# A change to a kernel

A Trainium2 kernel in raw Bass. Each change is traced through the code before it is run; then its result is given, and at the end why.

## The inputs

From the reference program:

~~~python
D_MODEL = 1024
BATCH = 1
SEQ = 256
DEPTH = 1
HA_HEADS = 8
HA_DK = 128
HA_DV = 128
CHUNK = 64
LRU_WIDTH = 1024
LRU_HEADS = 4
LRU_BLOCK = LRU_WIDTH // LRU_HEADS
CONV_WIDTH = 4
RG_C = 8.0
N_EXPERTS = 32
TOP_K = 4
D_FF = 1024
SWIGLU_LIMIT = 7.0
SWIGLU_ALPHA = 1.702
EPS = 1e-5
_IN_SIZES = (HA_HEADS * HA_DK, HA_HEADS * HA_DK, HA_HEADS * HA_DV, HA_HEADS * HA_DV,
             LRU_WIDTH, LRU_WIDTH, D_MODEL, D_MODEL)
IN_COLS = sum(_IN_SIZES)
kernel_name = "hgrn2_rglru_gated_merge_moe_block"
_drawn_inputs = setup_inputs
def setup_inputs(seed: int = 0) -> dict:
    key = jax.random.key(seed)
    ks = jax.random.split(key, 24)
    f32 = jnp.float32
    HK = HA_HEADS * HA_DK
    HV = HA_HEADS * HA_DV
    def nrm(k, shape, scale):
        return jax.random.normal(k, shape, f32) * scale
    a0 = jax.random.uniform(ks[11], (DEPTH, LRU_WIDTH), f32, 0.9, 0.999)
    s0 = a0 ** (1.0 / RG_C)
    lru_lambda = jnp.log(s0) - jnp.log1p(-s0)
    return {
        "x": nrm(ks[0], (BATCH, SEQ, D_MODEL), 1.0),
        "norm_mix": 1.0 + nrm(ks[1], (DEPTH, D_MODEL), 0.02),
        "w_in": nrm(ks[2], (DEPTH, D_MODEL, IN_COLS), D_MODEL ** -0.5),
        "lb_raw": nrm(ks[3], (DEPTH + 1, HK), 0.1),
        "gn_w": 1.0 + nrm(ks[4], (DEPTH, HV), 0.02),
        "conv_w": nrm(ks[5], (DEPTH, CONV_WIDTH, LRU_WIDTH), CONV_WIDTH ** -0.5),
        "conv_b": nrm(ks[6], (DEPTH, LRU_WIDTH), 0.01),
        "w_rg_a": nrm(ks[7], (DEPTH, LRU_HEADS, LRU_BLOCK, LRU_BLOCK), LRU_BLOCK ** -0.5),
        "b_rg_a": nrm(ks[8], (DEPTH, LRU_WIDTH), 0.01),
        "w_rg_x": nrm(ks[9], (DEPTH, LRU_HEADS, LRU_BLOCK, LRU_BLOCK), LRU_BLOCK ** -0.5),
        "b_rg_x": nrm(ks[10], (DEPTH, LRU_WIDTH), 0.01),
        "lru_lambda": lru_lambda,
        "w_proj_a": nrm(ks[12], (DEPTH, HV, D_MODEL), HV ** -0.5),
        "w_proj_b": nrm(ks[13], (DEPTH, LRU_WIDTH, D_MODEL), LRU_WIDTH ** -0.5),
        "w_out": nrm(ks[14], (DEPTH, D_MODEL, D_MODEL), D_MODEL ** -0.5),
        "norm_ffn": 1.0 + nrm(ks[15], (DEPTH, D_MODEL), 0.02),
        "w_router": nrm(ks[16], (DEPTH, D_MODEL, N_EXPERTS), D_MODEL ** -0.5),
        "b_router": nrm(ks[17], (DEPTH, N_EXPERTS), 0.01),
        "w_gu": nrm(ks[18], (DEPTH, N_EXPERTS, D_MODEL, 2 * D_FF), D_MODEL ** -0.5),
        "b_gu": nrm(ks[19], (DEPTH, N_EXPERTS, 2 * D_FF), 0.01),
        "w_down": nrm(ks[20], (DEPTH, N_EXPERTS, D_FF, D_MODEL), D_FF ** -0.5),
        "b_down": nrm(ks[21], (DEPTH, N_EXPERTS, D_MODEL), 0.01),
        "norm_final": 1.0 + nrm(ks[22], (D_MODEL,), 0.02),
    }
def setup_inputs(seed=0):
    import zlib
    import numpy as np
    out = dict(_drawn_inputs(seed))
    spreads = {}
    factors = {'lb_raw': 4.677,
     'gn_w': 2.864,
     'b_rg_a': 26.421,
     'b_rg_x': 22.068,
     'b_gu': 8.0,
     'b_down': 8.0,
     'norm_final': 7.979}
    for name, (base, spread) in spreads.items():
        noise = np.random.default_rng([zlib.crc32(name.encode()), seed]).standard_normal(out[name].shape)
        drawn = base * np.exp(spread * noise) if base else spread * noise
        out[name] = __import__('jax').numpy.asarray(drawn.astype(out[name].dtype))
    for name, factor in factors.items():
        out[name] = (out[name] * factor).astype(out[name].dtype)
    return out
~~~

## The kernel

This version passes the check below. Parts that the changes do not touch are left out, as marked.

~~~python
from contextlib import ExitStack
import numpy as np
import concourse.bass as bass
from concourse import mybir
P = 128
D = 1024
T = 256
TA = T // P
KC = D // P
HEADS = 8
CH = 64
NCH = T // CH
LH = 4
LB = 2
NE = 32
TOPK = 4
SLOTS = 64
PASSES = T // SLOTS
LIMIT = 7.0
ALPHA = 1.702
EPS = 1e-5
CONV = 4
RG_C = 8.0
RING = 12
TILE_F = 2048
E_TILES = 12
HG_TILES = 2 * HEADS
LRU_TILES = 3 * LH
MERGE_TILES = 2 * KC
OUT_TILES = 4
MIX_TILES = HG_TILES + LRU_TILES + MERGE_TILES + OUT_TILES
assert MIX_TILES % RING == 0 and E_TILES == RING
C_NMIX, C_NFFN, C_GN, C_CW, C_CB, C_BA, C_BX, C_LAM, C_LB0, C_LB1 = (8 * i for i in (0, 1, 2, 3, 7, 8, 9, 10, 11, 12))
N_VEC = 104
K_ID, K_MEAN, K_RESET, K_IOTA, K_TRI, K_ONE, K_WRAP, K_END = 0, 128, 256, 512, 640, 768, 896, 896 + NE + 1
ORDER = [("qf", h) if i == 0 else ("vg", h) for h in range(HEADS) for i in range(2)]
# ... lines 37 to 43 left out
TILE = {name: t for t, name in enumerate(ORDER)}
def build(nc, x, vecs, consts, causal, mixw, w_router, b_router, w_gu, b_gu, w_down, b_down, norm_final, out):
# ... lines 46 to 48 left out
    ALU = mybir.AluOpType
    ACT = mybir.ActivationFunctionType
    AX = mybir.AxisListType
    ctx = ExitStack()
    with ctx:
        def sb(name, shape, dt=f32):
            return ctx.enter_context(nc.sbuf_tensor(name, shape, dt))
        def sem(name):
            return ctx.enter_context(nc.semaphore(name))
        ring = sb("ring", [P, RING, TILE_F])
        cst = sb("cst", [P, K_END])
        causal_m = sb("causal_m", [P, P], i32)
# ... lines 61 to 64 left out
        reset_m = cst[:, K_RESET:K_RESET + T]
# ... lines 66 to 70 left out
        xn = sb("xn", [P, TA, D])
        hT = sb("hT", [P, KC, T])
        oA = sb("oA", [P, KC, T])
        oB = sb("oB", [P, KC, T])
        merged = sb("merged", [P, KC, T])
        ss = sb("ss", [P, 8])
        PSB = [ctx.enter_context(nc.psum_tensor(f"psb{i}", [P, 512], f32)) for i in range(8)]
        full = [sem(f"ring_full{i}") for i in range(RING)]
        tile_done = sem("tile_done")
        x_in = [sem(f"x_in{a}") for a in range(TA)]
        small_in = sem("small_in")
        causal_in = sem("causal_in")
        late_in = sem("late_in")
        out_done = sem("out_done")
        def slot_of(t):
            return t % RING
# ... lines 87 to 89 left out
        xn_ready = sem("xn_ready")
# ... lines 91 to 95 left out
        sigq_ready, sigf_ready, sigg_ready = sem("sigq_ready"), sem("sigf_ready"), sem("sigg_ready")
        qs_ready = sem("qs_ready")
        f_ready = sem("f_ready")
        lnf_ready = sem("lnf_ready")
        bcum_ready = sem("bcum_ready")
        exps_ready = sem("exps_ready")
        kq_ready = sem("kq_ready")
        v_ready = sem("v_ready")
        gs_ready = sem("gs_ready")
        st1_done = sem("st1_done")
        sc_ready = sem("sc_ready")
        st2_done = sem("st2_done")
        state_ready = sem("state_ready")
        o_done = sem("o_done")
        osq_ready = sem("osq_ready")
        o_copied = sem("o_copied")
        ms_done = sem("ms_done")
        r_ready = sem("r_ready")
        oA_ready = sem("oA_ready")
        xb_copied = sem("xb_copied")
        xc_ready = sem("xc_ready")
        rsig_ready = sem("rsig_ready")
        tanh_ready = sem("tanh_ready")
        w_ready = sem("w_ready")
        decay_ready = sem("decay_ready")
        mult_ready = sem("mult_ready")
        gsq_ready = sem("gsq_ready")
# ... lines 123 to 126 left out
        m_ready = sem("m_ready")
        x1_ready = sem("x1_ready")
        yo_done = sem("yo_done")
# ... lines 130 to 133 left out
        mask_ready = sem("mask_ready")
# ... lines 135 to 156 left out
        scr = {}
# ... lines 158 to 162 left out
        q_in, k_in, k_dec = sb("q_in", [P, T]), sb("k_in", [P, T]), sb("k_dec", [P, T])
        gs = [sb(f"gs{i}", [P, T]) for i in range(2)]
        o_sb = [sb(f"o_sb{i}", [P, T]) for i in range(2)]
        v_sb = [sb(f"v_sb{i}", [P, TA, P]) for i in range(2)]
        decs = [sb(f"decs{i}", [P, NCH]) for i in range(2)]
        kdT = sb("kdT", [P, TA, P])
        sc_sb = sb("sc_sb", [P, TA, P])
        S_sb = sb("S_sb", [P, NCH - 1, P])
        dv = sb("dv", [P, 96])
        LBV, OML, C8, NC8, Y8, T0, T1, T2, T3, T4 = (8 * i for i in range(10))
        xpad = sb("xpad", [P, LB, T + CONV - 1])
        xc = sb("xc", [P, LB, T])
        LR = [sb(f"lr{i}", [P, LB, T]) for i in range(8)]
        wr = sb("wr", [P, KC, NE])
        br = sb("br", [P, NE])
# ... lines 178 to 180 left out
        lg = sb("lg", [P, TA, NE])
# ... lines 182 to 202 left out
        ysb = LR[3][:, :, :].rearrange("p b n -> p (b n)")
        def v1(c):
            return vec[:, c:c + 1]
        def d1(c):
            return dv[:, c:c + 1]
# ... lines 208 to 218 left out
            def load_expert(it, e):
                for i in range(E_TILES):
                    sp.wait_ge(tile_done, it * E_TILES + (MIX_TILES - RING + i + 1))
                    src = (w_gu[e, i] if i < KC else
                           w_down[e, 2 * P * (i - KC):2 * P * (i - KC + 1), :].rearrange("(b p) n -> p b n", p=P))
                    dst = ring[:, i, :] if i < KC else ring[:, i, :].rearrange("p (b n) -> p b n", b=2)
                    sp.dma_start(dst, src).then_inc(full[i], 16)
# ... lines 226 to 238 left out
        def _(pool):
            pool.dma_start(causal_m[:, :], causal).then_inc(causal_in, 16)
            pool.dma_start(wr[:, :, :], w_router).then_inc(late_in, 16)
            pool.dma_start(br[:, :], b_router).then_inc(late_in, 16)
            pool.wait_ge(tile_done, MIX_TILES - OUT_TILES)
            pool.dma_start(ysb, b_down).then_inc(late_in, 16)
            pool.dma_start(nfin, norm_final).then_inc(late_in, 16)
            pool.dma_start(bgu, b_gu).then_inc(late_in, 16)
        @block.tensor
        def _(pe):
            def arrived(t):
                pe.wait_ge(full[slot_of(t)], 16 * (t // RING + 1))
            def wblk(t, b, k):
                o = b * D + k * P
                return ring[:, slot_of(t), o:o + P]
            def transposes(a, bank0):
                for kb in range(2):
                    for k4 in range(4):
                        k = 4 * kb + k4
                        last = nc.tensor.transpose(PSB[bank0 + kb][:, k4 * P:(k4 + 1) * P], xn[:, a, k * P:(k + 1) * P],
                                                   ident)
                    last.then_inc(xT_done, 1)
# ... lines 261 to 264 left out
            def proj_T(bank, col, t, b, rhs):
                for k in range(KC):
                    last = nc.tensor.matmul(PSB[bank][:, col:col + T], wblk(t, b, k), rhs[:, k, :],
                                            start=(k == 0), stop=(k == KC - 1))
                return last
# ... lines 270 to 343 left out
            def two_blocks(bank, t):
                arrived(t)
                proj_T(bank, 0, t, 0, hT)
                proj_T(bank, T, t, 1, hT).then_inc(tile_done, 1)
            for n in range(LH):
                bk, nbk = 4 * (n % 2), 4 * ((n + 1) % 2)
# ... lines 350 to 367 left out
                for g in range(2):
                    for j in range(LB):
                        for i in range(LB):
                            o = g * 512 + i * T + j * P
                            last = nc.tensor.matmul(PSB[bk + 2 + g][:, j * T:(j + 1) * T], ring[:, slot_of(t), o:o + P],
                                                    xc[:, i, :], start=(i == 0), stop=(i == LB - 1))
                last.then_inc(tile_done, 1)
                if n + 1 < LH:
                    if n >= 1:
                        pe.wait_ge(oB_ready, n)
                    two_blocks(nbk + 1, TILE["gate", n + 1])
            pe.wait_ge(oA_ready, HEADS)
            pe.wait_ge(oB_ready, LH - 1)
            for m in range(KC):
                t = TILE["mgate", m]
                bk = 2 * (m % 2)
                if m >= 2:
                    pe.wait_ge(m_ready, m - 1)
                two_blocks(bk, t)
                arrived(t + 1)
                proj_T(bk + 1, 0, t + 1, 0, oA)
                if m == 0:
                    pe.wait_ge(oB_ready, LH)
                proj_T(bk + 1, T, t + 1, 1, oB).then_inc(tile_done, 1)
            pe.wait_ge(m_ready, KC)
            for a in range(TA):
                for i in range(OUT_TILES):
                    t = TILE["out", i]
                    if a == 0:
                        arrived(t)
                    for k2 in range(2):
                        k = 2 * i + k2
                        for n2 in range(2):
                            o = k2 * D + n2 * 512
                            last = nc.tensor.matmul(PSB[2 * a + n2][:, :], merged[:, k, a * P:(a + 1) * P],
                                                    ring[:, slot_of(t), o:o + 512], start=(k == 0), stop=(k == KC - 1))
                    if a == 0 and i == OUT_TILES - 1:
                        last.then_inc(yo_done, 1)
                    elif a == TA - 1:
                        last.then_inc(tile_done, 1)
            pe.wait_ge(late_in, 80)
            for a in range(TA):
                pe.wait_ge(xn_ready, TA + a + 1)
                transposes(a, 4)
                pe.wait_ge(hT_ready, 2 * (TA + a + 1))
                if a == 1:
                    pe.wait_ge(mask_ready, 1)
                for k in range(KC):
                    last = nc.tensor.matmul(PSB[6][:, a * NE:(a + 1) * NE], hT[:, k, a * P:(a + 1) * P], wr[:, k, :],
                                            start=(k == 0), stop=(k == KC - 1))
                last.then_inc(lg_done, 1)
            pe.wait_ge(mask_ready, 2)
            nc.tensor.matmul(PSB[7][:, 0:NE], tri_m, mask[:, 0, :], start=True, stop=True)
            nc.tensor.matmul(PSB[7][:, NE:2 * NE], ones_m, mask[:, 0, :], start=True, stop=False)
            nc.tensor.matmul(PSB[7][:, NE:2 * NE], tri_m, mask[:, 1, :], start=False, stop=True)
            nc.tensor.matmul(PSB[7][:, 2 * NE:3 * NE], ones_m, mask[:, 0, :], start=True, stop=False)
            nc.tensor.matmul(PSB[7][:, 2 * NE:3 * NE], ones_m, mask[:, 1, :], start=False, stop=True).then_inc(rank_done, 1)
            def gather(it):
                pe.wait_ge(sel_ready, it + 1)
                for k in range(KC):
                    for a in range(TA):
                        last = nc.tensor.matmul(PSB[7][:, k * SLOTS:(k + 1) * SLOTS], xn[:, a, k * P:(k + 1) * P],
                                                sel[:, a, :], start=(a == 0), stop=(a == TA - 1))
                last.then_inc(gath_done, 1)
            def scatter(last_one=False):
                for a in range(TA):
                    for n2 in range(2):
                        r = n2 * SLOTS
                        last = nc.tensor.matmul(PSB[2 * a + n2][:, :], gT[r:r + SLOTS, a * P:(a + 1) * P],
                                                ysb[r:r + SLOTS, :], start=False, stop=False, skip_group_check=True)
                    if last_one:
                        last.then_inc(moe_done, 1)
                return last
# ... lines 441 to 500 left out
        def _(act):
            step = [0]
            def link(ins):
                step[0] += 1
                ins.then_inc(act_step, 1)
                act.wait_ge(act_step, step[0])
            def ln_exp_tables():
                nc.scalar.preload_act_table_set("natural_log_exp_and_others")
            def rstd(src, c, junk):
                link(nc.scalar.activation(junk, src, ACT.Square, accum_out=ss[:, c:c + 1]))
                link(nc.scalar.activation(ss[:, c:c + 1], ss[:, c:c + 1], ACT.Ln, scale=1.0 / D, bias=eps_t[:, :]))
                return nc.scalar.activation(ss[:, c:c + 1], ss[:, c:c + 1], ACT.Exp, scale=-0.5)
# ... lines 513 to 520 left out
            S = scr
# ... lines 522 to 567 left out
            XSQ, ARG, SIG, RS, IG, AD, TH, W = LR
            def copy_branch(n):
                act.wait_ge(tile_done, TILE["xb", n] + 1)
                if n >= 1:
                    act.wait_ge(xc_ready, n)
                nc.scalar.activation(xpad[:, :, CONV - 1:], PSB[4 * (n % 2)][:, :].rearrange("p (b n) -> p b n", b=LB),
                                     ACT.Copy).then_inc(xb_copied, 1)
            copy_branch(0)
            for n in range(LH):
                bk = 4 * (n % 2)
                act.wait_ge(tile_done, TILE["gate", n] + 1)
                if n >= 1:
                    act.wait_ge(oB_ready, n)
                nc.scalar.activation(XSQ[:, :, :], PSB[bk + 1][:, :].rearrange("p (b n) -> p b n", b=LB),
                                     ACT.Square).then_inc(gsq_ready, 1)
                if n + 1 < LH:
                    copy_branch(n + 1)
                act.wait_ge(tile_done, TILE["rg", n] + 1)
                for g, (dst, bc) in enumerate(((RS, C_BA), (IG, C_BX))):
                    for j in range(LB):
# ... lines 588 to 594 left out
                act.wait_ge(garg_ready, n + 1)
                nc.scalar.activation(SIG[:, :, :], ARG[:, :, :], ACT.Sigmoid, scale=1.5957691216057308).then_inc(gsig_ready, 1)
                ln_exp_tables()
                for j in range(LB):
                    last = nc.scalar.activation(AD[:, j, :], RS[:, j, :], ACT.Exp, scale=d1(C8 + LB * n + j))
                last.then_inc(decay_ready, 1)
                act.wait_ge(w_ready, n + 1)
                link(nc.scalar.activation(W[:, :, :], W[:, :, :], ACT.Ln))
                nc.scalar.activation(W[:, :, :], W[:, :, :], ACT.Exp, scale=0.5).then_inc(mult_ready, 1)
            for m in range(KC):
                act.wait_ge(tile_done, TILE["mgate", m] + 1)
                if m >= 2:
                    act.wait_ge(m_ready, m - 1)
                nc.scalar.activation(msig[m % 2], PSB[2 * (m % 2)][:, :], ACT.Sigmoid).then_inc(msig_ready, 1)
            ln_exp_tables()
            for a in range(TA):
                act.wait_ge(x1_ready, 2 * a + 2)
                rstd(xn[:, a, :], 2 + a, junk).then_inc(ssq_ready, 1)
            for a in range(TA):
                act.wait_ge(negmax_ready, a + 1)
                nc.scalar.activation(e4[:, a, 0:TOPK], top[:, a, 0:TOPK], ACT.Exp, bias=e4[:, a, 4:5],
                                     accum_out=e4[:, a, 5:6]).then_inc(e4_ready, 1)
            act.wait_ge(gT_done, 1)
            nc.scalar.activation(gT[:, :], PSB[6][:, 0:T], ACT.Copy).then_inc(gT_ready, 1)
            def expert(it):
                act.wait_ge(glu_ready, it + 1)
                act.wait_ge(act_ready, it + 1)
                nc.scalar.activation(sg[:, :], glu[:, :], ACT.Sigmoid, scale=ALPHA).then_inc(sig_ready, 1)
                act.wait_ge(gT_done, it + 2)
                nc.scalar.activation(gT[:, :], PSB[6][:, 0:T], ACT.Copy).then_inc(gT_ready, 1)
                act.wait_ge(tile_done, it * E_TILES + (MIX_TILES + E_TILES))
                nc.scalar.activation(ysb[:, :], PSB[6][:, :], ACT.Copy).then_inc(y_ready, 1)
            with act.Fori(0, NE) as e:
# ... lines 628 to 635 left out
            for a in range(TA):
                act.wait_ge(x2_ready, 2 * a + 2)
                rstd(x_t[:, a, :], 4 + a, xn[:, a, :]).then_inc(frs_ready, 1)
        @block.vector
        def _(dve):
            V = nc.vector
            chain = {"sem": dve_step, "n": 0}
            def link(ins):
                chain["n"] += 1
                ins.then_inc(chain["sem"], 1)
                dve.wait_ge(chain["sem"], chain["n"])
# ... lines 647 to 650 left out
            link(V.memset(ranks[:, :, PASSES * NE:], -1.0))
            V.memset(gates[:, :, PASSES * NE:], 0.0).then_inc(vec_ready, 1)
            dve.wait_ge(small_in, 32)
            lam = vec[:, C_LAM:C_LAM + 8]
            c8 = lambda c: dv[:, c:c + 8]
            link(V.tensor_scalar(c8(T0), lam, -1.0, None, ALU.mult))
            link(V.tensor_tensor(c8(Y8), lam, c8(T0), ALU.max))
            V.tensor_tensor(c8(LBV), vec[:, C_LB0:C_LB0 + 8], vec[:, C_LB1:C_LB1 + 8], ALU.subtract).then_inc(vec_ready, 1)
            def normed(src, c, a):
                dve.wait_ge(ssq_ready, c + a + 1)
                V.tensor_scalar(xn[:, a, :], src[:, a, :], ss[:, c + a:c + a + 1], None, ALU.mult).then_inc(xn_ready, 1)
            def fill_hT(a, bank0, c_norm, count):
                for kb in range(2):
                    dve.wait_ge(xT_done, count + kb + 1)
                    w = vec[:, c_norm + 4 * kb:c_norm + 4 * kb + 4].unsqueeze(2).to_broadcast([P, 4, P])
                    V.tensor_tensor(hT[:, 4 * kb:4 * kb + 4, a * P:(a + 1) * P],
                                    PSB[bank0 + kb][:, :].rearrange("p (k t) -> p k t", k=4), w, ALU.mult).then_inc(hT_ready, 1)
# ... lines 668 to 672 left out
            link(V.tensor_scalar(c8(LBV), c8(LBV), 1.0, None, ALU.add))
            link(V.reciprocal(c8(LBV), c8(LBV)))
            link(V.tensor_scalar(c8(OML), c8(LBV), -1.0, 1.0, ALU.mult, ALU.add))
            dve.wait_ge(causal_in, 16)
            S = scr
            for h in range(HEADS + 2):
                p, pp = h - 1, h - 2
# ... lines 680 to 683 left out
                    V.tensor_tensor(gs[p % 2][:, :], PSB[3][:, 0:T], S["sigg"][:, :], ALU.mult).then_inc(gs_ready, 1)
# ... lines 685 to 688 left out
                    V.tensor_tensor(S["qs"][:, :], PSB[0][:, 0:T], S["sigq"][:, :], ALU.mult).then_inc(qs_ready, 1)
# ... lines 690 to 696 left out
                if h < HEADS:
                    dve.wait_ge(sigf_ready, h + 1)
                    if h >= 1:
                        dve.wait_ge(lnf_ready, h)
                    V.tensor_scalar(S["f"][:, :], S["sigf"][:, :], d1(OML + h), d1(LBV + h), ALU.mult, ALU.add).then_inc(f_ready, 1)
                    dve.wait_ge(f_ready, h + 1)
                    V.tensor_scalar(S["k"][:, :], S["f"][:, :], -1.0, 1.0, ALU.mult, ALU.add)
                if 0 <= p < HEADS:
# ... lines 705 to 707 left out
                    V.scalar_tensor_tensor(S_sb[:, 2, :], S_sb[:, 1, :], decs[p % 2][:, 2:3], PSB[4][:, P:2 * P],
                                           ALU.mult, ALU.add).then_inc(state_ready, 1)
                if h < HEADS:
                    dve.wait_ge(lnf_ready, h + 1)
                    if h >= 1:
                        dve.wait_ge(exps_ready, h)
                    link(V.tensor_tensor_scan(S["bcum"][:, :], reset_m, S["lnf"][:, :], 0.0, ALU.mult, ALU.add))
                    b3 = S["bcum"][:, :].rearrange("p (n c) -> p n c", c=CH)
                    V.tensor_tensor(S["dlast"][:, :].rearrange("p (n c) -> p n c", c=CH),
                                    b3[:, :, CH - 1:CH].to_broadcast([P, NCH, CH]), b3, ALU.subtract).then_inc(bcum_ready, 1)
                if pp >= 0:
                    dve.wait_ge(r_ready, pp + 1)
                    link(V.tensor_tensor(o_sb[pp % 2][:, :], o_sb[pp % 2][:, :], S["rinv"][:, :], ALU.mult))
# ... lines 721 to 730 left out
                    V.tensor_copy(decs[h % 2][:, :], S["eb"][:, CH - 1::CH])
                    V.tensor_tensor(q_in[:, :], S["qs"][:, :], S["eb"][:, :], ALU.mult)
                    V.tensor_tensor(k_in[:, :], S["k"][:, :], S["enb"][:, :], ALU.mult)
                    V.tensor_tensor(k_dec[:, :], S["k"][:, :], S["edec"][:, :], ALU.mult).then_inc(kq_ready, 1)
            link(V.tensor_scalar(c8(T1), c8(Y8), 2.0, None, ALU.add))
            link(V.reciprocal(c8(T1), c8(T1)))
            link(V.tensor_tensor(c8(T1), c8(Y8), c8(T1), ALU.mult))
            link(V.tensor_tensor(c8(T2), c8(T1), c8(T1), ALU.mult))
            link(V.memset(c8(T3), 1.0 / 17))
            for m in (15, 13, 11, 9, 7, 5, 3, 1):
                link(V.tensor_tensor(c8(T3), c8(T3), c8(T2), ALU.mult))
                link(V.tensor_scalar(c8(T3), c8(T3), 1.0 / m, None, ALU.add))
            link(V.tensor_tensor(c8(T3), c8(T3), c8(T1), ALU.mult))
            link(V.tensor_scalar(c8(T0), c8(T0), 0.0, None, ALU.max))
            link(V.scalar_tensor_tensor(c8(T3), c8(T3), 2.0, c8(T0), ALU.mult, ALU.add))
            link(V.tensor_scalar(c8(NC8), c8(T3), RG_C, None, ALU.mult))
            V.tensor_scalar(c8(C8), c8(T3), -RG_C, None, ALU.mult).then_inc(vec_ready, 1)
            XSQ, ARG, SIG, RS, IG, AD, TH, W = LR
            for n in range(LH):
                bk = 4 * (n % 2)
                dve.wait_ge(xb_copied, n + 1)
                if n >= 1:
                    dve.wait_ge(tile_done, TILE["rg", n - 1] + 1)
                for k in range(CONV):
                    for b in range(LB):
                        c = LB * n + b
                        if k == 0:
                            last = V.tensor_scalar(xc[:, b, :], xpad[:, b, 0:T], v1(C_CW + c), v1(C_CB + c), ALU.mult, ALU.add)
                        else:
                            last = V.scalar_tensor_tensor(xc[:, b, :], xpad[:, b, k:k + T], v1(C_CW + 8 * k + c),
                                                          xc[:, b, :], ALU.mult, ALU.add)
                    if k < CONV - 1:
                        link(last)
                    else:
                        last.then_inc(xc_ready, 1)
                gate_ps = PSB[bk + 1][:, :].rearrange("p (b n) -> p b n", b=LB)
                dve.wait_ge(gsq_ready, n + 1)
                link(V.tensor_scalar(XSQ[:, :, :], XSQ[:, :, :], 0.044715, 1.0, ALU.mult, ALU.add))
                V.tensor_tensor(ARG[:, :, :], gate_ps, XSQ[:, :, :], ALU.mult).then_inc(garg_ready, 1)
                dve.wait_ge(tanh_ready, n + 1)
                link(V.tensor_scalar(W[:, :, :], TH[:, :, :], 1.0, None, ALU.add))
                link(V.reciprocal(W[:, :, :], W[:, :, :]))
                link(V.scalar_tensor_tensor(W[:, :, :], TH[:, :, :], 2.0, W[:, :, :], ALU.mult, ALU.mult))
                V.tensor_scalar(W[:, :, :], W[:, :, :], 2.0 ** -64, None, ALU.max).then_inc(w_ready, 1)
                dve.wait_ge(gsig_ready, n + 1)
                link(V.tensor_tensor(SIG[:, :, :], gate_ps, SIG[:, :, :], ALU.mult))
                dve.wait_ge(rsig_ready, n + 1)
                link(V.tensor_tensor(IG[:, :, :], xc[:, :, :], IG[:, :, :], ALU.mult))
                dve.wait_ge(mult_ready, n + 1)
                link(V.memset(W[:, :, 0:1], 1.0))
                link(V.tensor_tensor(IG[:, :, :], IG[:, :, :], W[:, :, :], ALU.mult))
# ... lines 782 to 784 left out
                link(last)
                V.tensor_tensor(oB[:, LB * n:LB * (n + 1), :], ARG[:, :, :], SIG[:, :, :], ALU.mult).then_inc(oB_ready, 1)
            for m in range(KC):
                dve.wait_ge(msig_ready, m + 1)
                dve.wait_ge(tile_done, TILE["mproj", m] + 1)
                s2 = msig[m % 2]
                link(V.tensor_tensor(s2, PSB[1 + 2 * (m % 2)][:, :], s2, ALU.mult))
                V.tensor_tensor(merged[:, m, :], s2[:, 0:T], s2[:, T:2 * T], ALU.add).then_inc(m_ready, 1)
            V.memset(gsel[:, :, :], 0.0)
            for a in range(TA):
                dve.wait_ge(*((yo_done, 1) if a == 0 else (tile_done, MIX_TILES)))
                for n2 in range(2):
                    c = slice(n2 * 512, (n2 + 1) * 512)
                    V.tensor_tensor(xn[:, a, c], PSB[2 * a + n2][:, :], x_t[:, a, c], ALU.add).then_inc(x1_ready, 1)
            dve.wait_ge(late_in, 80)
            iota_k = iota_m[:, 0:NE].unsqueeze(1).to_broadcast([P, TOPK, NE])
            def choose(a):
                dve.wait_ge(lg_done, a + 1)
                link(V.tensor_tensor(lg[:, a, :], PSB[6][:, a * NE:(a + 1) * NE], br[:, :], ALU.add))
                link(V.max(top[:, a, :], lg[:, a, :]))
                V.tensor_scalar(e4[:, a, 4:5], top[:, a, 0:1], -1.0, None, ALU.mult).then_inc(negmax_ready, 1)
                link(V.max_index(topi[:, a, :], top[:, a, :], lg[:, a, :]))
                link(V.tensor_copy(topf[:, a, :], topi[:, a, :]))
                link(V.tensor_tensor(oneh[:, :, :], iota_k, topf[:, a, 0:TOPK].unsqueeze(2).to_broadcast([P, TOPK, NE]),
                                     ALU.is_equal))
                V.tensor_reduce(mask[:, a, :], oneh[:, :, :].rearrange("p k e -> p e k"), AX.X, ALU.add).then_inc(mask_ready, 1)
                dve.wait_ge(e4_ready, a + 1)
                link(V.reciprocal(e4[:, a, 5:6], e4[:, a, 5:6]))
                link(V.tensor_tensor(oneh[:, :, :], oneh[:, :, :], e4[:, a, 0:TOPK].unsqueeze(2).to_broadcast([P, TOPK, NE]),
                                     ALU.mult))
                link(V.tensor_reduce(gate[:, a, :], oneh[:, :, :].rearrange("p k e -> p e k"), AX.X, ALU.add))
                link(V.tensor_scalar(gates[:, a, 0:NE], gate[:, a, :], e4[:, a, 5:6], None, ALU.mult))
                V.tensor_copy(gsel[:, a, :].rearrange("p (h e) -> p h e", h=2)[:, :, 0:NE],
                              gates[:, a, 0:NE].unsqueeze(1).to_broadcast([P, 2, NE])).then_inc(gated, 1)
            dve.wait_ge(x1_ready, 2)
            normed(xn, 2, 0)
            fill_hT(0, 4, C_NFFN, 4)
            dve.wait_ge(x1_ready, 4)
            normed(xn, 2, 1)
            choose(0)
            fill_hT(1, 4, C_NFFN, 6)
            choose(1)
            dve.wait_ge(gated, 2)
            V.tensor_copy(cmax[:, :], e4[:, 0, 5:6]).then_inc(gsel_ready, 1)
            dve.wait_ge(rank_done, 1)
# ... lines 830 to 834 left out
            STEPS = 2
            nffn_b = vec[:, C_NFFN:C_NFFN + KC].unsqueeze(2).to_broadcast([P, KC, SLOTS])
            def select(it):
                for a in range(TA):
                    last = V.tensor_scalar(sel[:, a, :], iota_m[:, 0:SLOTS], ranks[:, a, bass.ds(it, 1)], None, ALU.is_equal)
                last.then_inc(sel_ready, 1)
            def take_gathered():
                V.tensor_tensor(xs[:, :, :], PSB[7][:, :].rearrange("p (k s) -> p k s", k=KC), nffn_b,
                                ALU.mult).then_inc(xs_ready, 1)
            def expert(it, e):
                chain = [it * STEPS]
                def link(ins):
                    chain[0] = chain[0] + 1
                    ins.then_inc(moe_step, 1)
                    dve.wait_ge(moe_step, chain[0])
# ... lines 850 to 898 left out
def constants():
    c = np.zeros((P, K_END), np.float32)
    c[:, K_ID:K_ID + P] = np.eye(P)
    c[:, K_MEAN:K_MEAN + P] = 1.0 / P
    c[:, K_RESET:K_RESET + T] = np.arange(T) % CH != 0
    c[:, K_IOTA:K_IOTA + P] = np.arange(P) % SLOTS
    c[:, K_TRI:K_TRI + P] = np.triu(np.ones((P, P)), 1)
    c[:, K_ONE:K_ONE + P] = 1.0
    c[:NE, K_WRAP:K_WRAP + NE + 1] = np.eye(NE)[:, np.arange(NE + 1) % NE]
    j, i = np.arange(P)[:, None], np.arange(P)[None, :]
    causal = ((i >= j) & (i // CH == j // CH)).astype(np.int32)
    return c, causal
def kernel(**inputs):
# ... lines 912 to 914 left out
    def cols(v):
        return v.reshape(-1, P).T
    vecs = np.concatenate([cols(i[n]) for n in ("norm_mix", "norm_ffn", "gn_w", "conv_w", "conv_b", "b_rg_a", "b_rg_x",
                                                 "lru_lambda", "lb_raw")], axis=1)
    def block(w, c):
        return w[:, c * P:(c + 1) * P].reshape(KC, P, P).transpose(1, 0, 2).reshape(P, D)
# ... lines 921 to 947 left out
    arrays = {
# ... lines 949 to 951 left out
        "b_router": np.tile(i["b_router"], (P, 1)),
        "w_gu": w_gu, "b_gu": b_gu, "w_down": i["w_down"][0], "b_down": b_down,
        "norm_final": np.tile(i["norm_final"][None], (P, 1)),
# ... lines 955 to 957 left out
    args = [nc.dram_tensor(k, a.shape, mybir.dt.from_np(a.dtype), kind="ExternalInput").ap() for k, a in arrays.items()]
    args.append(nc.dram_tensor("out_y", (T, D), mybir.dt.float32, kind="ExternalOutput").ap())
# ... lines 960 to 963 left out
~~~

## The check

Each version is built for the chip and then run in the instruction-level simulator with its race detector on. The run must end, and the outputs must be finite and agree with the reference within bounds. A version can fail by a data race, a semaphore race, a deadlock, NaN or inf, wrong values, a read of memory that it has not written, or a refusal by the build. The simulator fills memory that was never written with NaN and refuses most reads of bytes that still belong to an earlier tile. The race detector takes semaphore waits and drains, with what follows from them, as order. Queue order serves between TensorE's matmuls and transposes, except in the row-tile case below; on another engine it does not order a compute instruction's write after an earlier compute instruction's read, whatever the distance. It also counts as data races, when nothing orders them, two engines on one PSUM bank and 32-partition quadrant, reads included; two matmuls from different row tiles of one tiling mode into one bank and quadrant; and two Pool instructions in which different Q7 cores both read or both write the same 16 partitions, the cores being counted from each operand's start partition. A wait on an engine's compute instruction covers its earlier compute instructions. Most reads of SBUF or PSUM bytes last written under another tensor's name are refused, padding included.

## Change 1, to the kernel above

~~~diff
--- before.py
+++ after.py
@@ -116,6 +116,7 @@
         xc_ready = sem("xc_ready")
         rsig_ready = sem("rsig_ready")
         tanh_ready = sem("tanh_ready")
+        th_ready, lns_ready = sem("th_ready"), sem("lns_ready")
         w_ready = sem("w_ready")
         decay_ready = sem("decay_ready")
         mult_ready = sem("mult_ready")
@@ -171,7 +172,7 @@
         dv = sb("dv", [P, 96])
         LBV, OML, C8, NC8, Y8, T0, T1, T2, T3, T4 = (8 * i for i in range(10))
         xpad = sb("xpad", [P, LB, T + CONV - 1])
-        xc = sb("xc", [P, LB, T])
+        xc = [sb(f"xc{i}", [P, LB, T]) for i in range(2)]
         LR = [sb(f"lr{i}", [P, LB, T]) for i in range(8)]
         wr = sb("wr", [P, KC, NE])
         br = sb("br", [P, NE])
@@ -370,7 +371,7 @@
                         for i in range(LB):
                             o = g * 512 + i * T + j * P
                             last = nc.tensor.matmul(PSB[bk + 2 + g][:, j * T:(j + 1) * T], ring[:, slot_of(t), o:o + P],
-                                                    xc[:, i, :], start=(i == 0), stop=(i == LB - 1))
+                                                    xc[n % 2][:, i, :], start=(i == 0), stop=(i == LB - 1))
                 last.then_inc(tile_done, 1)
                 if n + 1 < LH:
                     if n >= 1:
@@ -389,33 +390,37 @@
                 if m == 0:
                     pe.wait_ge(oB_ready, LH)
                 proj_T(bk + 1, T, t + 1, 1, oB).then_inc(tile_done, 1)
-            pe.wait_ge(m_ready, KC)
-            for a in range(TA):
-                for i in range(OUT_TILES):
-                    t = TILE["out", i]
-                    if a == 0:
-                        arrived(t)
-                    for k2 in range(2):
-                        k = 2 * i + k2
-                        for n2 in range(2):
-                            o = k2 * D + n2 * 512
-                            last = nc.tensor.matmul(PSB[2 * a + n2][:, :], merged[:, k, a * P:(a + 1) * P],
-                                                    ring[:, slot_of(t), o:o + 512], start=(k == 0), stop=(k == KC - 1))
-                    if a == 0 and i == OUT_TILES - 1:
-                        last.then_inc(yo_done, 1)
-                    elif a == TA - 1:
-                        last.then_inc(tile_done, 1)
-            pe.wait_ge(late_in, 80)
-            for a in range(TA):
-                pe.wait_ge(xn_ready, TA + a + 1)
-                transposes(a, 4)
+            def project_out(a, i):
+                t = TILE["out", i]
+                for k2 in range(2):
+                    k = 2 * i + k2
+                    for n2 in range(2):
+                        o = k2 * D + n2 * 512
+                        last = nc.tensor.matmul(PSB[2 * a + n2][:, :], merged[:, k, a * P:(a + 1) * P],
+                                                ring[:, slot_of(t), o:o + 512], start=(k == 0), stop=(k == KC - 1))
+                return last
+            def logits(a):
                 pe.wait_ge(hT_ready, 2 * (TA + a + 1))
-                if a == 1:
-                    pe.wait_ge(mask_ready, 1)
                 for k in range(KC):
-                    last = nc.tensor.matmul(PSB[6][:, a * NE:(a + 1) * NE], hT[:, k, a * P:(a + 1) * P], wr[:, k, :],
+                    last = nc.tensor.matmul(PSB[6 + a][:, 0:NE], hT[:, k, a * P:(a + 1) * P], wr[:, k, :],
                                             start=(k == 0), stop=(k == KC - 1))
                 last.then_inc(lg_done, 1)
+            pe.wait_ge(m_ready, KC)
+            for i in range(OUT_TILES):
+                arrived(TILE["out", i])
+                last = project_out(0, i)
+            last.then_inc(yo_done, 1)
+            pe.wait_ge(late_in, 80)
+            project_out(1, 0).then_inc(tile_done, 1)
+            project_out(1, 1).then_inc(tile_done, 1)
+            pe.wait_ge(xn_ready, TA + 1)
+            transposes(0, 4)
+            project_out(1, 2).then_inc(tile_done, 1)
+            logits(0)
+            project_out(1, 3).then_inc(tile_done, 1)
+            pe.wait_ge(xn_ready, TA + 2)
+            transposes(1, 4)
+            logits(1)
             pe.wait_ge(mask_ready, 2)
             nc.tensor.matmul(PSB[7][:, 0:NE], tri_m, mask[:, 0, :], start=True, stop=True)
             nc.tensor.matmul(PSB[7][:, NE:2 * NE], ones_m, mask[:, 0, :], start=True, stop=False)
@@ -598,8 +603,10 @@
                 for j in range(LB):
                     last = nc.scalar.activation(AD[:, j, :], RS[:, j, :], ACT.Exp, scale=d1(C8 + LB * n + j))
                 last.then_inc(decay_ready, 1)
+                act.wait_ge(th_ready, n + 1)
+                nc.scalar.activation(W[:, :, :], TH[:, :, :], ACT.Ln, bias=1.0)
+                nc.scalar.activation(TH[:, :, :], TH[:, :, :], ACT.Ln, scale=2.0).then_inc(lns_ready, 1)
                 act.wait_ge(w_ready, n + 1)
-                link(nc.scalar.activation(W[:, :, :], W[:, :, :], ACT.Ln))
                 nc.scalar.activation(W[:, :, :], W[:, :, :], ACT.Exp, scale=0.5).then_inc(mult_ready, 1)
             for m in range(KC):
                 act.wait_ge(tile_done, TILE["mgate", m] + 1)
@@ -610,7 +617,6 @@
             for a in range(TA):
                 act.wait_ge(x1_ready, 2 * a + 2)
                 rstd(xn[:, a, :], 2 + a, junk).then_inc(ssq_ready, 1)
-            for a in range(TA):
                 act.wait_ge(negmax_ready, a + 1)
                 nc.scalar.activation(e4[:, a, 0:TOPK], top[:, a, 0:TOPK], ACT.Exp, bias=e4[:, a, 4:5],
                                      accum_out=e4[:, a, 5:6]).then_inc(e4_ready, 1)
@@ -673,65 +679,6 @@
             link(V.tensor_scalar(c8(LBV), c8(LBV), 1.0, None, ALU.add))
             link(V.reciprocal(c8(LBV), c8(LBV)))
             link(V.tensor_scalar(c8(OML), c8(LBV), -1.0, 1.0, ALU.mult, ALU.add))
-            dve.wait_ge(causal_in, 16)
-            S = scr
-            for h in range(HEADS + 2):
-                p, pp = h - 1, h - 2
-                if 0 <= p < HEADS:
-                    dve.wait_ge(sigg_ready, p + 1)
-                    if p >= 2:
-                        dve.wait_ge(oA_ready, p - 1)
-                    V.tensor_tensor(gs[p % 2][:, :], PSB[3][:, 0:T], S["sigg"][:, :], ALU.mult).then_inc(gs_ready, 1)
-                if h < HEADS:
-                    dve.wait_ge(sigq_ready, h + 1)
-                    if h >= 1:
-                        dve.wait_ge(kq_ready, h)
-                    V.tensor_tensor(S["qs"][:, :], PSB[0][:, 0:T], S["sigq"][:, :], ALU.mult).then_inc(qs_ready, 1)
-                if 0 <= p < HEADS:
-                    dve.wait_ge(st1_done, p + 1)
-                    if p >= 1:
-                        dve.wait_ge(o_done, p)
-                    for a in range(TA):
-                        V.copy_predicated(sc_sb[:, a, :], causal_m[:, :], PSB[4][:, a * P:(a + 1) * P])
-                    V.tensor_copy(kdT[:, :, :], PSB[5][:, 0:T].rearrange("p (a n) -> p a n", a=TA)).then_inc(sc_ready, 1)
-                if h < HEADS:
-                    dve.wait_ge(sigf_ready, h + 1)
-                    if h >= 1:
-                        dve.wait_ge(lnf_ready, h)
-                    V.tensor_scalar(S["f"][:, :], S["sigf"][:, :], d1(OML + h), d1(LBV + h), ALU.mult, ALU.add).then_inc(f_ready, 1)
-                    dve.wait_ge(f_ready, h + 1)
-                    V.tensor_scalar(S["k"][:, :], S["f"][:, :], -1.0, 1.0, ALU.mult, ALU.add)
-                if 0 <= p < HEADS:
-                    dve.wait_ge(st2_done, p + 1)
-                    link(V.tensor_copy(S_sb[:, 0, :], PSB[4][:, 0:P]))
-                    link(V.scalar_tensor_tensor(S_sb[:, 1, :], S_sb[:, 0, :], decs[p % 2][:, 1:2], PSB[5][:, 0:P], ALU.mult, ALU.add))
-                    V.scalar_tensor_tensor(S_sb[:, 2, :], S_sb[:, 1, :], decs[p % 2][:, 2:3], PSB[4][:, P:2 * P],
-                                           ALU.mult, ALU.add).then_inc(state_ready, 1)
-                if h < HEADS:
-                    dve.wait_ge(lnf_ready, h + 1)
-                    if h >= 1:
-                        dve.wait_ge(exps_ready, h)
-                    link(V.tensor_tensor_scan(S["bcum"][:, :], reset_m, S["lnf"][:, :], 0.0, ALU.mult, ALU.add))
-                    b3 = S["bcum"][:, :].rearrange("p (n c) -> p n c", c=CH)
-                    V.tensor_tensor(S["dlast"][:, :].rearrange("p (n c) -> p n c", c=CH),
-                                    b3[:, :, CH - 1:CH].to_broadcast([P, NCH, CH]), b3, ALU.subtract).then_inc(bcum_ready, 1)
-                if pp >= 0:
-                    dve.wait_ge(r_ready, pp + 1)
-                    link(V.tensor_tensor(o_sb[pp % 2][:, :], o_sb[pp % 2][:, :], S["rinv"][:, :], ALU.mult))
-                    V.scalar_tensor_tensor(oA[:, pp, :], o_sb[pp % 2][:, :], v1(C_GN + pp), gs[pp % 2][:, :],
-                                           ALU.mult, ALU.mult).then_inc(oA_ready, 1)
-                if h < HEADS:
-                    dve.wait_ge(exps_ready, h + 1)
-                if 0 <= p < HEADS:
-                    dve.wait_ge(o_done, p + 1)
-                    if p >= 2:
-                        dve.wait_ge(oA_ready, p - 1)
-                    V.tensor_copy(o_sb[p % 2][:, :], PSB[7][:, 0:T]).then_inc(o_copied, 1)
-                if h < HEADS:
-                    V.tensor_copy(decs[h % 2][:, :], S["eb"][:, CH - 1::CH])
-                    V.tensor_tensor(q_in[:, :], S["qs"][:, :], S["eb"][:, :], ALU.mult)
-                    V.tensor_tensor(k_in[:, :], S["k"][:, :], S["enb"][:, :], ALU.mult)
-                    V.tensor_tensor(k_dec[:, :], S["k"][:, :], S["edec"][:, :], ALU.mult).then_inc(kq_ready, 1)
             link(V.tensor_scalar(c8(T1), c8(Y8), 2.0, None, ALU.add))
             link(V.reciprocal(c8(T1), c8(T1)))
             link(V.tensor_tensor(c8(T1), c8(Y8), c8(T1), ALU.mult))
@@ -745,37 +692,100 @@
             link(V.scalar_tensor_tensor(c8(T3), c8(T3), 2.0, c8(T0), ALU.mult, ALU.add))
             link(V.tensor_scalar(c8(NC8), c8(T3), RG_C, None, ALU.mult))
             V.tensor_scalar(c8(C8), c8(T3), -RG_C, None, ALU.mult).then_inc(vec_ready, 1)
+            dve.wait_ge(causal_in, 16)
+            S = scr
+            for h in range(HEADS + 2):
+                p, pp = h - 1, h - 2
+                if 0 <= p < HEADS:
+                    dve.wait_ge(sigg_ready, p + 1)
+                    if p >= 2:
+                        dve.wait_ge(oA_ready, p - 1)
+                    V.tensor_tensor(gs[p % 2][:, :], PSB[3][:, 0:T], S["sigg"][:, :], ALU.mult).then_inc(gs_ready, 1)
+                if h < HEADS:
+                    dve.wait_ge(sigq_ready, h + 1)
+                    if h >= 1:
+                        dve.wait_ge(kq_ready, h)
+                    V.tensor_tensor(S["qs"][:, :], PSB[0][:, 0:T], S["sigq"][:, :], ALU.mult).then_inc(qs_ready, 1)
+                if 0 <= p < HEADS:
+                    dve.wait_ge(st1_done, p + 1)
+                    if p >= 1:
+                        dve.wait_ge(o_done, p)
+                    for a in range(TA):
+                        V.copy_predicated(sc_sb[:, a, :], causal_m[:, :], PSB[4][:, a * P:(a + 1) * P])
+                    V.tensor_copy(kdT[:, :, :], PSB[5][:, 0:T].rearrange("p (a n) -> p a n", a=TA)).then_inc(sc_ready, 1)
+                if h < HEADS:
+                    dve.wait_ge(sigf_ready, h + 1)
+                    if h >= 1:
+                        dve.wait_ge(lnf_ready, h)
+                    V.tensor_scalar(S["f"][:, :], S["sigf"][:, :], d1(OML + h), d1(LBV + h), ALU.mult, ALU.add).then_inc(f_ready, 1)
+                    dve.wait_ge(f_ready, h + 1)
+                    V.tensor_scalar(S["k"][:, :], S["f"][:, :], -1.0, 1.0, ALU.mult, ALU.add)
+                if 0 <= p < HEADS:
+                    dve.wait_ge(st2_done, p + 1)
+                    link(V.tensor_copy(S_sb[:, 0, :], PSB[4][:, 0:P]))
+                    link(V.scalar_tensor_tensor(S_sb[:, 1, :], S_sb[:, 0, :], decs[p % 2][:, 1:2], PSB[5][:, 0:P], ALU.mult, ALU.add))
+                    V.scalar_tensor_tensor(S_sb[:, 2, :], S_sb[:, 1, :], decs[p % 2][:, 2:3], PSB[4][:, P:2 * P],
+                                           ALU.mult, ALU.add).then_inc(state_ready, 1)
+                if h < HEADS:
+                    dve.wait_ge(lnf_ready, h + 1)
+                    if h >= 1:
+                        dve.wait_ge(exps_ready, h)
+                    link(V.tensor_tensor_scan(S["bcum"][:, :], reset_m, S["lnf"][:, :], 0.0, ALU.mult, ALU.add))
+                    b3 = S["bcum"][:, :].rearrange("p (n c) -> p n c", c=CH)
+                    V.tensor_tensor(S["dlast"][:, :].rearrange("p (n c) -> p n c", c=CH),
+                                    b3[:, :, CH - 1:CH].to_broadcast([P, NCH, CH]), b3, ALU.subtract).then_inc(bcum_ready, 1)
+                if pp >= 0:
+                    dve.wait_ge(r_ready, pp + 1)
+                    link(V.tensor_tensor(o_sb[pp % 2][:, :], o_sb[pp % 2][:, :], S["rinv"][:, :], ALU.mult))
+                    V.scalar_tensor_tensor(oA[:, pp, :], o_sb[pp % 2][:, :], v1(C_GN + pp), gs[pp % 2][:, :],
+                                           ALU.mult, ALU.mult).then_inc(oA_ready, 1)
+                if h < HEADS:
+                    dve.wait_ge(exps_ready, h + 1)
+                if 0 <= p < HEADS:
+                    dve.wait_ge(o_done, p + 1)
+                    if p >= 2:
+                        dve.wait_ge(oA_ready, p - 1)
+                    V.tensor_copy(o_sb[p % 2][:, :], PSB[7][:, 0:T]).then_inc(o_copied, 1)
+                if h < HEADS:
+                    V.tensor_copy(decs[h % 2][:, :], S["eb"][:, CH - 1::CH])
+                    V.tensor_tensor(q_in[:, :], S["qs"][:, :], S["eb"][:, :], ALU.mult)
+                    V.tensor_tensor(k_in[:, :], S["k"][:, :], S["enb"][:, :], ALU.mult)
+                    V.tensor_tensor(k_dec[:, :], S["k"][:, :], S["edec"][:, :], ALU.mult).then_inc(kq_ready, 1)
             XSQ, ARG, SIG, RS, IG, AD, TH, W = LR
-            for n in range(LH):
-                bk = 4 * (n % 2)
+            def convolve(n):
+                x_c = xc[n % 2]
                 dve.wait_ge(xb_copied, n + 1)
-                if n >= 1:
-                    dve.wait_ge(tile_done, TILE["rg", n - 1] + 1)
+                if n >= 2:
+                    dve.wait_ge(tile_done, TILE["rg", n - 2] + 1)
                 for k in range(CONV):
                     for b in range(LB):
                         c = LB * n + b
                         if k == 0:
-                            last = V.tensor_scalar(xc[:, b, :], xpad[:, b, 0:T], v1(C_CW + c), v1(C_CB + c), ALU.mult, ALU.add)
+                            last = V.tensor_scalar(x_c[:, b, :], xpad[:, b, 0:T], v1(C_CW + c), v1(C_CB + c), ALU.mult, ALU.add)
                         else:
-                            last = V.scalar_tensor_tensor(xc[:, b, :], xpad[:, b, k:k + T], v1(C_CW + 8 * k + c),
-                                                          xc[:, b, :], ALU.mult, ALU.add)
+                            last = V.scalar_tensor_tensor(x_c[:, b, :], xpad[:, b, k:k + T], v1(C_CW + 8 * k + c),
+                                                          x_c[:, b, :], ALU.mult, ALU.add)
                     if k < CONV - 1:
                         link(last)
                     else:
                         last.then_inc(xc_ready, 1)
+            convolve(0)
+            for n in range(LH):
+                bk = 4 * (n % 2)
                 gate_ps = PSB[bk + 1][:, :].rearrange("p (b n) -> p b n", b=LB)
                 dve.wait_ge(gsq_ready, n + 1)
                 link(V.tensor_scalar(XSQ[:, :, :], XSQ[:, :, :], 0.044715, 1.0, ALU.mult, ALU.add))
                 V.tensor_tensor(ARG[:, :, :], gate_ps, XSQ[:, :, :], ALU.mult).then_inc(garg_ready, 1)
+                if n + 1 < LH:
+                    convolve(n + 1)
                 dve.wait_ge(tanh_ready, n + 1)
-                link(V.tensor_scalar(W[:, :, :], TH[:, :, :], 1.0, None, ALU.add))
-                link(V.reciprocal(W[:, :, :], W[:, :, :]))
-                link(V.scalar_tensor_tensor(W[:, :, :], TH[:, :, :], 2.0, W[:, :, :], ALU.mult, ALU.mult))
-                V.tensor_scalar(W[:, :, :], W[:, :, :], 2.0 ** -64, None, ALU.max).then_inc(w_ready, 1)
+                V.tensor_scalar(TH[:, :, :], TH[:, :, :], 2.0 ** -64, None, ALU.max).then_inc(th_ready, 1)
                 dve.wait_ge(gsig_ready, n + 1)
                 link(V.tensor_tensor(SIG[:, :, :], gate_ps, SIG[:, :, :], ALU.mult))
                 dve.wait_ge(rsig_ready, n + 1)
-                link(V.tensor_tensor(IG[:, :, :], xc[:, :, :], IG[:, :, :], ALU.mult))
+                link(V.tensor_tensor(IG[:, :, :], xc[n % 2][:, :, :], IG[:, :, :], ALU.mult))
+                dve.wait_ge(lns_ready, n + 1)
+                V.tensor_tensor(W[:, :, :], TH[:, :, :], W[:, :, :], ALU.subtract).then_inc(w_ready, 1)
                 dve.wait_ge(mult_ready, n + 1)
                 link(V.memset(W[:, :, 0:1], 1.0))
                 link(V.tensor_tensor(IG[:, :, :], IG[:, :, :], W[:, :, :], ALU.mult))
@@ -791,16 +801,17 @@
                 link(V.tensor_tensor(s2, PSB[1 + 2 * (m % 2)][:, :], s2, ALU.mult))
                 V.tensor_tensor(merged[:, m, :], s2[:, 0:T], s2[:, T:2 * T], ALU.add).then_inc(m_ready, 1)
             V.memset(gsel[:, :, :], 0.0)
-            for a in range(TA):
+            def residual(a):
                 dve.wait_ge(*((yo_done, 1) if a == 0 else (tile_done, MIX_TILES)))
                 for n2 in range(2):
                     c = slice(n2 * 512, (n2 + 1) * 512)
                     V.tensor_tensor(xn[:, a, c], PSB[2 * a + n2][:, :], x_t[:, a, c], ALU.add).then_inc(x1_ready, 1)
+                dve.wait_ge(x1_ready, 2 * a + 2)
             dve.wait_ge(late_in, 80)
             iota_k = iota_m[:, 0:NE].unsqueeze(1).to_broadcast([P, TOPK, NE])
             def choose(a):
                 dve.wait_ge(lg_done, a + 1)
-                link(V.tensor_tensor(lg[:, a, :], PSB[6][:, a * NE:(a + 1) * NE], br[:, :], ALU.add))
+                link(V.tensor_tensor(lg[:, a, :], PSB[6 + a][:, 0:NE], br[:, :], ALU.add))
                 link(V.max(top[:, a, :], lg[:, a, :]))
                 V.tensor_scalar(e4[:, a, 4:5], top[:, a, 0:1], -1.0, None, ALU.mult).then_inc(negmax_ready, 1)
                 link(V.max_index(topi[:, a, :], top[:, a, :], lg[:, a, :]))
@@ -816,14 +827,11 @@
                 link(V.tensor_scalar(gates[:, a, 0:NE], gate[:, a, :], e4[:, a, 5:6], None, ALU.mult))
                 V.tensor_copy(gsel[:, a, :].rearrange("p (h e) -> p h e", h=2)[:, :, 0:NE],
                               gates[:, a, 0:NE].unsqueeze(1).to_broadcast([P, 2, NE])).then_inc(gated, 1)
-            dve.wait_ge(x1_ready, 2)
-            normed(xn, 2, 0)
-            fill_hT(0, 4, C_NFFN, 4)
-            dve.wait_ge(x1_ready, 4)
-            normed(xn, 2, 1)
-            choose(0)
-            fill_hT(1, 4, C_NFFN, 6)
-            choose(1)
+            for a in range(TA):
+                residual(a)
+                normed(xn, 2, a)
+                fill_hT(a, 4, C_NFFN, 4 + 2 * a)
+                choose(a)
             dve.wait_ge(gated, 2)
             V.tensor_copy(cmax[:, :], e4[:, 0, 5:6]).then_inc(gsel_ready, 1)
             dve.wait_ge(rank_done, 1)
~~~

### Trace

1. Hunks in order.
- New semaphores `th_ready`, `lns_ready`.
- `xc` becomes two buffers of [P, 2, 256].
- The PE gate matmuls read `xc[n % 2]`.
- The output projection and the logits are put into `project_out` and `logits`. Logits for a=1 move from PSB[6] to PSB[7], and the a=1 projection interleaves with the transposes.
- ACT gets two Ln instructions on `TH`, replacing the linked Ln on `W`.
- The e4 Exp joins the rstd loop.
- The DVE C8 chain moves ahead of the head loop.
- DVE gets `convolve`, run one block ahead. The `W` arithmetic shrinks to a max on `TH` and a subtract.
- The DVE residual, norm, hT and choose steps run per a.

2. Space: `xc` adds 2 KiB per partition. The total cannot be formed from the printed lines. Lines 182 to 202, which may name views, are left out.

3. Does `convolve(n+1)` overwrite a buffer still being read?
- At n=0, `convolve(1)` writes xc[1], which has no earlier reader.
- At n=1, `convolve(2)` writes xc[0]. Its readers are PE rg 0 and the DVE `IG` product of trip 0. It waits for `tile_done, TILE["rg", 0] + 1`, and the `IG` product was linked.
- At n=2, `convolve(3)` writes xc[1], with the rg 1 wait and the `IG` link of trip 1.
- Each tap is linked before the next. The last tap, which increments `xc_ready`, is covered by the link on `SIG` before `xc[n % 2]` is read again.
This place is ordered.

4. Can `xpad` be overwritten early, or the early convolution deadlock?
- ACT `copy_branch(n+1)` waits for `xc_ready, n + 1`, and `convolve(n)` supplies that before trip n's gate work.
- `convolve(n+1)` waits for `xb_copied, n + 2`, which ACT gives right after `gsq_ready` and before it waits for rg n.
- The PE lines that project xb n+1 are left out. ACT already demanded that tile before rg n, so the new DVE wait asks for nothing later in PE order.
No cycle shows.

5. New ACT pair in the LRU loop, trip n=0.
- ACT writes `TH` by the left-out lines and raises `tanh_ready`.
- DVE waits for it, runs `V.tensor_scalar(TH..., 2.0 ** -64, None, ALU.max)` in place and raises `th_ready` to 1.
- ACT waits for `th_ready` 1 and issues `nc.scalar.activation(W[:, :, :], TH[:, :, :], ACT.Ln, bias=1.0)`. This reads all of `TH`, writes `W`, and has no increment.
- The next ACT instruction is `nc.scalar.activation(TH[:, :, :], TH[:, :, :], ACT.Ln, scale=2.0).then_inc(lns_ready, 1)`. This writes all of `TH`.

6. Is the second instruction's write of `TH` ordered after the first one's read of it? Between them stands no `link`, no `act.wait_ge` and no drain. The only wait before both is `th_ready`, which concerns the DVE. `lns_ready` is raised by the second and waited on by the DVE, so it orders both before the subtract, not one before the other. ACT's queue is strict FIFO in issue, but the check states that off TensorE queue order does not order a write after an earlier read. The two accesses cover the same 512 fp32 per partition on 128 partitions. The removed line carried `link(...)` around its Ln; the new pair carries none. Nothing closes this, and it occurs on every schedule for n = 0, 1, 2, 3.

7. Are the other `W` and `TH` edges sound?
- DVE `W = TH - W` waits for `lns_ready`, which covers both Ln instructions.
- ACT Exp on `W` waits for `w_ready`.
- The next tanh write of `TH` follows that wait, so the DVE read is over.
- The first Ln's write of `W` in trip n follows ACT's wait `oB_ready, n`, behind the DVE's linked `IG` product.
- Values: exp(0.5(ln 2t − ln(1+t))) equals the old square root of 2t/(1+t), and the max keeps ln finite.

8. C8 chain moved up: `Y8` is first made by the DVE and presumably altered by ACT in left-out lines. The wait before `c8(T1)` may stand in lines 668 to 672, also left out. If it covers only `LBV`, a further race would exist; this is not settled. The final `vec_ready` increment keeps its order among the `vec_ready` increments.

9. Output projection.
- For a=0, four tiles accumulate in banks 0 and 1, then `yo_done`.
- For a=1, banks 2 and 3 get k = 0..7 over four calls, each raising `tile_done` once, so the total stays MIX_TILES.
- DVE `residual(0)` touches banks 0 and 1 while PE writes 2 and 3.
- `residual(1)` waits for MIX_TILES.
- `logits(0)` writes bank 6 and `logits(1)` bank 7, so `choose(0)` reading bank 6 does not meet it.
- The rank matmuls write bank 7 after `mask_ready` 2, which follows the linked read of `PSB[7]` in `choose(1)`.
- `transposes(1, 4)` follows the `hT_ready` wait of `logits(0)`, which closes DVE's reads of banks 4 and 5.

10. Does the per-a loop deadlock?
- DVE: `residual(0)` gives `x1_ready` 2, ACT gives `ssq_ready`, and `normed` gives `xn_ready` TA+1.
- PE transposes and does `logits(0)`. `choose(0)` raises `negmax_ready` 1, then waits for `e4_ready` 1.
- ACT serves that before its a=1 wait for `x1_ready` 4, which DVE raises in `residual(1)` after `choose(0)`.
- PE meanwhile finishes `project_out(1, 3)`. All waits are met.

11. Weighing: the certain fault is step 6, an in-place Ln writing `TH` beside the preceding Ln's unfenced read on ScalarE. Step 8 is only possible and would be the same class if real. The forecast is a data race report on `lr6` in the LRU loop.

Verdict before the run: it fails with a data race (chance of passing: 5 in 100).

### Result

The version passed the check.

## Why change 1 passed

A near version deadlocked:

~~~text
DeadlockException: Deadlock detected!
simulate(): machine quiescent with 56 timeline(s) still parked — deadlock:
  core 0 I-1475: parked on SemWait { wait: SyncWait { sync_type: semaphore, id: 122, ant_name: Some("xn_ready"), wait_mode: sem_ge_imm, wait_value: Some(4), wait_reg: None }, receive_overhead_ns: 29 }
  core 0 I-2159: parked on SemWait { wait: SyncWait { sync_type: semaphore, id: 164, ant_name: Some("x1_ready"), wait_mode: sem_ge_imm, wait_value: Some(4), wait_reg: None }, receive_overhead_ns: 8 }
~~~

From that version to this one:

~~~diff
--- before.py
+++ after.py
@@ -618,5 +618,4 @@
                 act.wait_ge(x1_ready, 2 * a + 2)
                 rstd(xn[:, a, :], 2 + a, junk).then_inc(ssq_ready, 1)
-            for a in range(TA):
                 act.wait_ge(negmax_ready, a + 1)
                 nc.scalar.activation(e4[:, a, 0:TOPK], top[:, a, 0:TOPK], ACT.Exp, bias=e4[:, a, 4:5],
~~~

The easiest place to break is the ScalarE tail. After `choose(0)` raises `negmax_ready` to 1, the DVE waits for `e4_ready` 1. Only afterwards does `residual(1)` raise `x1_ready` to 3 and 4. ScalarE must therefore issue the a=0 Exp before it waits for `x1_ready` 4. Removing the second `for a in range(TA):` gives that order: `rstd` for a=0, `act.wait_ge(negmax_ready, a + 1)`, the Exp with `.then_inc(e4_ready, 1)`, and then the a=1 wait.

The near version keeps that loop line, so ScalarE asks for `x1_ready` 4 first. This matches the wait parked on `x1_ready` 4. The other printed wait, `xn_ready` 4, is `pe.wait_ge(xn_ready, TA + 2)`, which needs `normed(xn, 2, 1)`. The DVE is likely parked on `e4_ready` 1; the message does not print that one. The deciding rule comes from the code: a semaphore wait ends only if its increments do not depend on what stands behind it.

PSUM also stays ordered. `residual(0)` uses banks 0 and 1 while TensorE fills 2 and 3. The logits of a=1 have bank 7, whose linked read precedes `mask_ready` 2.

The trace in hindsight. Step 6 turned the forecast. It quoted the two Ln instructions and called the second one's write of `TH` unordered after the first one's read, a certain race. The check's stated rule supports that reading, and no printed wait stands between the two, yet the run reported nothing. Why the detector accepts the pair is not established. For a chip, the Trainium skill gives a strict FIFO queue for ScalarE ("TensorE: Matmul & The Clock Gate"), but ScalarE's own page says back-to-back ACTIVATEs overlap by about 93 ns. The pass settles nothing there.

Step 10 reached the real risk and closed it correctly: ScalarE serves `e4_ready` 1 before its wait for `x1_ready` 4. It did not name the removed loop line as what makes this so.

Step 8's second race was left open. The passing run reports none, and the printed lines do not decide it.

To carry over. When a producer loop on one engine is fused per tile and waits for another engine's answer inside each trip, check that the answering engine's loops are fused the same way, so that no wait for tile 1 stands before the answer for tile 0.
